# A change to a kernel

A Trainium2 kernel in raw Bass. Each change is traced through the code before it is run; then its result is given, and at the end why.

## The inputs

From the reference program:

~~~python
D_MODEL = 1024
BATCH = 1
SEQ = 256
DEPTH = 2
N_A = DEPTH // 2
N_B = DEPTH - N_A
N_DENSE = (DEPTH + 1) // 2
N_MOE = DEPTH // 2
LA_HEADS = 8
LA_DK = 128
LA_DV = 128
QK_W = LA_HEADS * LA_DK
V_W = LA_HEADS * LA_DV
QKV_W = 2 * QK_W + V_W
A_PROJ_W = QKV_W + V_W + 2 * LA_HEADS
CONV_W = 4
CHUNK = 64
SW_HEADS = 16
SW_KV_HEADS = 4
SW_GROUP = SW_HEADS // SW_KV_HEADS
SW_HD = 64
Q_W = SW_HEADS * SW_HD
KV_W = SW_KV_HEADS * SW_HD
WINDOW = 128
BLOCK = 128
N_BUCKETS = 32
MAX_DIST = 128
D_FF = 3584
N_EXPERTS = 8
TOP_K = 2
EPS = 1e-6
NEG_INF = -1e30
kernel_name = "yoco_gdn_swa_sink_moe"
_drawn_inputs = setup_inputs
def setup_inputs(seed: int = 0) -> dict:
    key = jax.random.key(seed)
    ks = iter(jax.random.split(key, 32))
    D = D_MODEL
    def nrm(shape, scale):
        return jax.random.normal(next(ks), shape, jnp.float32) * scale
    def gain(shape):
        return 1.0 + nrm(shape, 0.02)
    x = nrm((BATCH, SEQ, D), 1.0)
    a_norm = gain((N_A, D))
    a_w_in = nrm((N_A, D, A_PROJ_W), D ** -0.5)
    a_conv = nrm((N_A, CONV_W, QKV_W), CONV_W ** -0.5)
    a_log_decay = jnp.log(jax.random.uniform(next(ks), (N_A, LA_HEADS), jnp.float32, 1.0, 16.0))
    dt = jnp.exp(jax.random.uniform(next(ks), (N_A, LA_HEADS), jnp.float32,
                                    math.log(1e-3), math.log(1e-1)))
    a_dt_bias = dt + jnp.log(-jnp.expm1(-dt))
    a_out_norm = gain((N_A, LA_DV))
    a_w_out = nrm((N_A, V_W, D), V_W ** -0.5)
    kv_norm = gain((D,))
    kv_w = nrm((D, 2 * KV_W), D ** -0.5)
    k_norm = gain((SW_HD,))
    b_norm = gain((N_B, D))
    b_w_q = nrm((N_B, D, Q_W), D ** -0.5)
    q_norm = gain((N_B, SW_HD))
    b_sinks = nrm((N_B, SW_HEADS), 1.0)
    b_w_o = nrm((N_B, Q_W, D), Q_W ** -0.5)
    rel_bias = nrm((N_BUCKETS, SW_HEADS), 0.5)
    ffn_norm = gain((DEPTH, D))
    dense_w_gate = nrm((N_DENSE, D, D_FF), D ** -0.5)
    dense_w_up = nrm((N_DENSE, D, D_FF), D ** -0.5)
    dense_w_down = nrm((N_DENSE, D_FF, D), D_FF ** -0.5)
    moe_router = nrm((N_MOE, D, N_EXPERTS), D ** -0.5)
    moe_w_gate = nrm((N_MOE, N_EXPERTS, D, D_FF), D ** -0.5)
    moe_w_up = nrm((N_MOE, N_EXPERTS, D, D_FF), D ** -0.5)
    moe_w_down = nrm((N_MOE, N_EXPERTS, D_FF, D), D_FF ** -0.5)
    return {"x": x, "a_norm": a_norm, "a_w_in": a_w_in, "a_conv": a_conv,
            "a_log_decay": a_log_decay, "a_dt_bias": a_dt_bias, "a_out_norm": a_out_norm,
            "a_w_out": a_w_out, "kv_norm": kv_norm, "kv_w": kv_w, "k_norm": k_norm,
            "b_norm": b_norm, "b_w_q": b_w_q, "q_norm": q_norm, "b_sinks": b_sinks,
            "b_w_o": b_w_o, "rel_bias": rel_bias, "ffn_norm": ffn_norm,
            "dense_w_gate": dense_w_gate, "dense_w_up": dense_w_up, "dense_w_down": dense_w_down,
            "moe_router": moe_router, "moe_w_gate": moe_w_gate, "moe_w_up": moe_w_up,
            "moe_w_down": moe_w_down}
def setup_inputs(seed=0):
    import zlib
    import numpy as np
    out = dict(_drawn_inputs(seed))
    spreads = {}
    factors = {'k_norm': 4.7, 'b_norm': 5.383, 'q_norm': 8.0, 'b_sinks': 22.081}
    for name, (base, spread) in spreads.items():
        noise = np.random.default_rng([zlib.crc32(name.encode()), seed]).standard_normal(out[name].shape)
        drawn = base * np.exp(spread * noise) if base else spread * noise
        out[name] = __import__('jax').numpy.asarray(drawn.astype(out[name].dtype))
    for name, factor in factors.items():
        out[name] = (out[name] * factor).astype(out[name].dtype)
    return out
~~~

## The kernel

This version passes the check below. Parts that the changes do not touch are left out, as marked.

~~~python
from contextlib import ExitStack
import concourse.bass as bass
from concourse import mybir
import numpy as np
F32 = mybir.dt.float32
F32R = mybir.dt.float32r
I32 = mybir.dt.int32
U32 = mybir.dt.uint32
ALU = mybir.AluOpType
ACT = mybir.ActivationFunctionType
AX = mybir.AxisListType.X
P = 128
D = 1024
KT = D // P
S = 256
TT = S // P
HEADS = 8
QKV = 3 * D
CH = 64
NCH = S // CH
UN = TT * HEADS
SW_HEADS, SW_KV, HD = 16, 4, 64
FF = 3584
FS = 512
NSL = FF // FS
EXPERTS = 8
WIN = 128
NWIN = -(-S // WIN)
ITEMS = NWIN * EXPERTS
SLOTS = 7
UNITS = 3 * NSL
HALVES = 2 * UNITS
NHB = 6
POWERS_Q = 9
AHEAD = NHB - 1
EPS = 1e-6
NEG = -1e30
N_BUCKETS, MAX_DIST = 32, 128
FL = 384
U_IN, U_OUT, U_FF = 0, 8, 10
U_KV = U_FF + 3 * NSL
U_Q, U_O = U_KV + 1, U_KV + 3
U_MOE = U_KV + 5
def g_unit(j):
    return 0 if j == 0 else 3 * j - 1
def d_unit(j):
    return 3 * j + 4 if j < NSL - 1 else 3 * NSL - 1
def ffn_sequence():
    seq = {}
    for j in range(NSL):
        seq[g_unit(j)] = ("gate", j)
        seq[g_unit(j) + 1] = ("up", j)
        seq[d_unit(j)] = ("down", j)
    return [seq[i] for i in range(3 * NSL)]
def constants():
    i = np.arange(P)
    same = (i[:, None] // CH) == (i[None, :] // CH)
    c = {
# ... lines 59 to 64 left out
        "iota_win": np.tile(np.arange(WIN), (P, 1)),
        "iota_item": np.tile(np.arange(ITEMS) // EXPERTS * WIN, (P, 1)),
        "neg_half": np.full((P, 32), -0.5),
        "iota8": np.tile(np.arange(EXPERTS), (P, 1)),
# ... lines 69 to 89 left out
    for col in range(FL):
        if ok[col]:
            table[bucket[col], col] = 1.0
        else:
            table[N_BUCKETS, col] = NEG
    return main, at, levels, table
def build(nc, x, a_norm, a_w_in, a_conv, a_log_decay, a_dt_bias, a_out_norm, a_w_out, kv_norm, kv_w,
# ... lines 97 to 99 left out
    NC_MAIN = c_main.shape[1]
    NLEV = c_levels.shape[1] // P
    with ExitStack() as ctx:
        def sb(name, shape, dt=F32):
            return ctx.enter_context(nc.sbuf_tensor(name, shape, dt))
        def sem(name):
            return ctx.enter_context(nc.semaphore(name))
# ... lines 107 to 109 left out
        BS = TT * D
# ... lines 111 to 119 left out
        HS_R, HNT_R, CBUF_R, ZBUF_R, XBUF_R = 0, 1, 2, 5, 6
# ... lines 121 to 128 left out
        bk = [ctx.enter_context(nc.psum_tensor(f"bank{i}", [P, 512], F32)) for i in range(8)]
        bias_dram = nc.dram_tensor("bias_table", (SW_HEADS, FL), F32, kind="Internal")
        def C(name, rows=P):
            a, b = at[name]
            return cst[0:rows, a:b]
        ident, ones = C("ident"), C("ones")
        def as_units(ap):
            return ap.rearrange("p (u d) -> p u d", d=P)
        def blocks(ap):
            if len(ap.shape) == 3:
                return ap.rearrange("p k (n t) -> p (k n) t", t=P)
            return ap.rearrange("p (n t) -> p n t", t=P)
        def as_kt(ap):
            return ap.rearrange("p (k t) -> p k t", t=S)
        HNT = as_kt(hnT[:, :])
        HS = hs[:, :].rearrange("p (t d) -> p t d", d=D)
        CONV = cbuf[:, :, :].rearrange("p b (m t) -> p (b m) t", t=S)
        ZT = as_kt(zbuf[:, :])
        R = [as_units(ring[:, 3 + i // 2, 4 * (i % 2):4 * (i % 2) + 4, :].rearrange("p k f -> p (k f)"))
             for i in range(8)]
        X = [as_units(xbuf[:, i, :]) for i in range(4)]
        CB = [as_units(cbuf[:, i, :]) for i in range(3)]
        HSU = as_units(hs[:, :])
        XSQ = xbuf[:, 0, :].rearrange("p (t d) -> p t d", d=D)
        LEV = hnT[:, 0:NLEV * P].rearrange("p (l c) -> p l c", c=P)
# ... lines 154 to 157 left out
        def sm(a, n):
            return small[:, a:a + n]
        DXH = as_kt(bufs_r[ZBUF_R][:, :])
        DXL = as_kt(bufs_r[HNT_R][:, :])
        DHT = [bufs_r[XBUF_R + b][:, :].rearrange("p (z i t) -> p z i t", z=2, i=4) for b in range(2)]
        DSG, DPR = (xbuf[:, 3, i * 4 * S:(i + 1) * 4 * S].rearrange("p (b t) -> p b t", b=4) for i in range(2))
        DHB = [bufs_r[i][:, :] for i in (CBUF_R, CBUF_R + 1, CBUF_R + 2, HS_R)]
        KVW = SW_KV * HD
        RBW = xbuf[0:N_BUCKETS + 1, 2, 0:SW_HEADS]
        RBT = xbuf[0:N_BUCKETS + 1, 2, SW_HEADS:SW_HEADS + FL]
        KVNT = as_kt(xbuf[:, 2, :])
        KVT = zbuf[:, 0:D].rearrange("p (t n) -> p t n", t=TT)
        KD = zbuf[:, D:2 * D].rearrange("p (t g d) -> p t g d", t=TT, g=SW_KV)
        KTD = hnT[:, 0:SW_KV * S].rearrange("p (g t) -> p g t", t=S)
        KSQ = cbuf[:, 2, 0:TT * KVW].rearrange("p (t n) -> p t n", t=TT)
        QSQ = cbuf[:, 0, :].rearrange("p (t n) -> p t n", t=TT)
        QTOK = xbuf[:, 3, :].rearrange("p (t n) -> p t n", t=TT)
        QT = as_kt(cbuf[:, 1, :])
        PR = [cbuf[:, b, :].rearrange("p (a k) -> p a k", a=8) for b in (2, 0)]
        PTR = hs[:, :].rearrange("p (b a q) -> p b a q", b=2, a=8)
        BIAS = xbuf[:, 0:2, :].rearrange("p b (a k) -> p (b a) k", k=S)
        OTOK = xbuf[:, 2, :].rearrange("p (t n) -> p t n", t=TT)
        OT = as_kt(xbuf[:, 3, :])
        PT_FILLS = [0, 2, 4, 8, 12]
        ROUTER = small[:, 280:344].rearrange("p (k n) -> p k n", n=EXPERTS)
        MASK = sm(160, 16).rearrange("p (t e) -> p t e", e=EXPERTS)
        POS, GATE = (small[:, 344 + i * TT * ITEMS:344 + (i + 1) * TT * ITEMS].rearrange("p (t e) -> p t e", t=TT)
                     for i in range(2))
        XF = xbuf[:, 0, KT * WIN:2 * KT * WIN].rearrange("p (k s) -> p k s", s=WIN)
        XH, XL = (bufs_r[XBUF_R][:, i * KT * WIN:(i + 1) * KT * WIN].rearrange("p (k s) -> p k s", s=WIN)
                  for i in range(2))
        MHT = bufs_r[XBUF_R + 1][:, 0:16 * WIN].rearrange("p (b z i s) -> p b z i s", b=2, z=2, i=4)
        MSG, MPR = xbuf[:, 2, 0:FS], xbuf[:, 2, FS:2 * FS]
        OE = [bufs_r[XBUF_R + 2][:, 0:D],
              bufs_r[XBUF_R + 1][:, 8 * WIN:8 * WIN + D]]
        GSLOT = small[:, 344 + 2 * TT * ITEMS:345 + 2 * TT * ITEMS]
        PICK, PICKW = (xbuf[:, 2, D + i * TT * WIN:D + (i + 1) * TT * WIN].rearrange("p (t s) -> p t s", t=TT)
                       for i in range(2))
        PICKT = bufs_r[XBUF_R + 2][:, D + 2 * TT * WIN:D + 2 * TT * WIN + S]
        HB = [bufs_r[i][:, :] for i in (CBUF_R, CBUF_R + 1, CBUF_R + 2, ZBUF_R, HNT_R, XBUF_R + 3)]
        EARLY = 4
        GA_FF0, GA_FF1, GA_KV, GA_B = 8, 16, 24, 32
        G_ON, G_Q, G_K = 40, 41, 42
        NORMS = [[(HNT, 0)], [(HNT, GA_FF0)], [(KVNT, GA_KV), (HNT, GA_B)], [(HNT, GA_FF1)]]
# ... lines 202 to 215 left out
            sem(n) for n in ("b_ready", "u_ready", "t_tp", "t_ready", "y_mm", "y_ready", "z_mm"))
        uw_mm, uw_ready = sem("uw_mm"), sem("uw_ready")
        ws_mm, vn_ready, ks_mm, st_ready, o_mm, o_raw, o_norm, o_tp, og_ready = (
            sem(n) for n in ("ws_mm", "vn_ready", "ks_mm", "st_ready", "o_mm", "o_raw", "o_norm", "o_tp", "og_ready"))
        wo_mm, dx_high, dx_low, d_wh, d_wl, d_used, d_out, sg_ready, pr_ready, hh_ready, ht_ready = (
            sem(n) for n in ("wo_mm", "dx_high", "dx_low", "d_wh", "d_wl", "d_used", "d_out", "sg_ready", "pr_ready",
                             "hh_ready", "ht_ready"))
        rb_one = sem("rb_one")
        rb_in, tb_mm, tb_ready, tb_out, bias_in = (sem(n) for n in ("rb_in", "tb_mm", "tb_ready", "tb_out", "bias_in"))
        kv_mm, q_mm, kvq_raw, k_scaled, rq_mm, rq_flipped, kt_tp, kt_ready, qt_tp, qt_ready = (
            sem(n) for n in ("kv_mm", "q_mm", "kvq_raw", "k_scaled", "rq_mm", "rq_flipped",
                            "kt_tp", "kt_ready", "qt_tp", "qt_ready"))
        sc_mm, sc_ready, mx_ready, ex_ready, pt_tp, pt_ready, av_mm, av_ready = (
            sem(n) for n in ("sc_mm", "sc_ready", "mx_ready", "ex_ready", "pt_tp", "pt_ready", "av_mm", "av_ready"))
        ot_tp, ot_ready, ao_mm = sem("ot_tp"), sem("ot_ready"), sem("ao_mm")
        rt_in, rt_mm, rt_ev, rt_ea, mask_ready, pos_mm, route_ready, flag_ready = (
            sem(n) for n in ("rt_in", "rt_mm", "rt_ev", "rt_ea", "mask_ready", "pos_mm", "route_ready", "flag_ready"))
        m_pick, m_gx, m_xf, m_xh, m_x, m_pt, m_pte = (
            sem(n) for n in ("m_pick", "m_gx", "m_xf", "m_xh", "m_x", "m_pt", "m_pte"))
        m_wh, m_wl, m_used = sem("m_wh"), sem("m_wl"), sem("m_used")
        m_sg, m_pr, m_tp, m_th, m_ht, m_oe, m_ol, m_y, m_h = (
            sem(n) for n in ("m_sg", "m_pr", "m_tp", "m_th", "m_ht", "m_oe", "m_ol", "m_y", "m_h"))
        stored = sem("stored")
        def cols(w, n):
            return w.rearrange("(k p) f -> p k f", p=P)[:, :, n * FS:(n + 1) * FS]
        def rows(w, n):
            return w[n * FS:(n + 1) * FS, :].rearrange("(i p) f -> p i f", p=P)
        def static_units():
            u = [("c", cols(a_w_in[0], n)) for n in range(8)]
            u += [("c", cols(a_w_out[0], n)) for n in range(2)]
            w = {"gate": dense_w_gate[0], "up": dense_w_up[0], "down": dense_w_down[0]}
            u += [("r", rows(w[k], j)) if k == "down" else ("c", cols(w[k], j)) for k, j in ffn_sequence()]
            u += [("c", cols(kv_w, 0))]
            u += [("c", cols(b_w_q[0], n)) for n in range(2)]
            u += [("c", cols(b_w_o[0], n)) for n in range(2)]
            return u
        def released(n):
            if n < U_OUT:
                return proj_mm, 2 * (n + 1)
            if n < U_FF:
                return wo_mm, 2 * (n - U_OUT + 1)
            if n < U_KV:
                return (d_used, 2 * (n - U_FF + 1)) if n < U_KV - 1 else (d_out, 4)
            if n < U_Q:
                return kv_mm, TT
            if n < U_O:
                return q_mm, TT * (n - U_Q + 1)
            return ao_mm, TT * (n - U_O + 1)
        def slot_c(s):
            return ring[:, s, :, :]
        def slot_r(s):
            return ring[:, s, :, :].rearrange("p k f -> p (k f)").rearrange("p (i f) -> p i f", f=D)
        def landed(eng, n):
            eng.wait_ge(slot_full[n % SLOTS], 16 * (n // SLOTS + 1))
        moe_w = {"gate": moe_w_gate[0], "up": moe_w_up[0], "down": moe_w_down[0]}
        def moe_src(kind, j, e):
            w = moe_w[kind][bass.ds(e, 1)]
            if kind == "down":
                return w[:, j * FS:(j + 1) * FS, :].rearrange("a (i p) f -> p (a i) f", p=P)
            return w.rearrange("a (k p) f -> p (a k) f", p=P)[:, :, j * FS:(j + 1) * FS]
        def moe_landed(eng, item, u):
            n = U_MOE + u
            eng.wait_ge(slot_full[n % SLOTS], 16 * (n // SLOTS + 1) + 16 * (UNITS // SLOTS) * item)
        def half_words(m, base):
            return ring[:, (base + m // 2) % SLOTS, 4 * (m % 2):4 * (m % 2) + 4, :].rearrange("p k f -> p (k f)")
        def half_low(m, base):
            return ring_r[(base + m // 2) % SLOTS][:, (m % 2) * BS:(m % 2 + 1) * BS]
        def g_half(j):
            return 2 * g_unit(j)
        def hidden_at(j, last):
            return HALVES - 3 if last and j == NSL - 1 else 6 * j + 5
        def t_half(j):
            return 6 * j + 5 if j < NSL - 1 else HALVES - 4
        def load(eng, kind, src, s):
            dst = slot_r(s) if kind == "r" else slot_c(s)
            eng.dma_start(dst, src).then_inc(slot_full[s], 16)
        block = ctx.enter_context(nc.Block())
        @block.sync
        def _(sp):
            units = static_units()
            sp.dma_start(h[:, :, :], x[0].rearrange("(t p) d -> p t d", p=P)).then_inc(x_in, 16)
            sp.dma_start(cst[:, :], c_main).then_inc(cst_in, 16)
            sp.dma_start(rows1, a_conv[0].rearrange("j (m p) -> (j m) p", p=P)).then_inc(par_in, 16)
            for r0, r1, src in ((0, KT, a_norm), (GA_FF0, GA_FF0 + 2 * KT, ffn_norm)):
                sp.dma_start(rows2[r0:r1, :], src.rearrange("l (m p) -> (l m) p", p=P)).then_inc(par_in, 16)
            for r0, src in ((GA_KV, kv_norm), (GA_B, b_norm[0])):
                sp.dma_start(rows2[r0:r0 + KT, :], src.rearrange("(m p) -> m p", p=P)).then_inc(par_in, 16)
            for n, (kind, src) in enumerate(units):
                if n == 1:
                    for c0, row in ((0, a_dt_bias), (8, a_log_decay), (16, b_sinks)):
                        sp.dma_start(bcv[:, c0:c0 + row.shape[1]], row[0].partition_broadcast(P)).then_inc(ba_in, 16)
                    sp.dma_start(wba, a_w_in[0].rearrange("(k p) f -> p k f", p=P)[:, :, QKV + D:QKV + D + 16]
                                 ).then_inc(ba_in, 16)
                if n >= SLOTS:
                    sp.wait_ge(*released(n - SLOTS))
                if n == U_FF:
                    sp.wait_ge(og_ready, 4)
                load(sp, kind, src, n % SLOTS)
            def expert_item(item, e, first):
                for u, (kind, j) in enumerate(ffn_sequence()):
                    n = U_MOE + u
                    if u < SLOTS and first:
                        sp.wait_ge(*released(n - SLOTS))
                    else:
                        sp.wait_ge(m_used, HALVES * item + 2 * (u - SLOTS + 1))
                    load(sp, "r" if kind == "down" else "c", moe_src(kind, j, e), n % SLOTS)
            expert_item(0, 0, True)
            with sp.Fori(1, EXPERTS) as e:
                expert_item(e, e, False)
            sp.wait_ge(flag_ready, 1)
            more = sp.value_load(flag[0:1, 0:1], min_val=0, max_val=S)
            with sp.If(more > WIN):
                with sp.Fori(1, NWIN) as w:
                    with sp.Fori(0, EXPERTS) as e:
                        expert_item(w * EXPERTS + e, e, False)
                sp.wait_ge(m_h, TT * 2 * ITEMS)
            for n in range(2):
                sp.wait_ge(m_h, TT * 2 * EXPERTS - TT * (1 - n))
                c = slice(n * FS, (n + 1) * FS)
                sp.dma_start(out[0].rearrange("(t p) d -> p t d", p=P)[:, :, c], h[:, :, c]).then_inc(stored, 16)
            sp.wait_ge(stored, 32)
        @block.gpsimd
        def _(pool):
            pool.dma_start(rows2[G_ON:G_ON + 1, :], a_out_norm).then_inc(prow_in, 16)
            for r0, src in ((G_Q, q_norm), (G_K, k_norm.rearrange("(a d) -> a d", a=1))):
                for half in range(2):
                    pool.dma_start(rows2[r0:r0 + 1, half * HD:(half + 1) * HD], src).then_inc(prow_in, 16)
            powers = [0]
            def power(ap):
                powers[0] += 1
                pool.wait_ge(pow_in, powers[0])
                pool.tensor_tensor(ap, ap, C("neg_half")[:, 0:ap.shape[1]], ALU.pow).then_inc(pow_out, 1)
            pool.wait_ge(cst_in, 16)
            power(sm(192, TT))
            power(sm(200, UN))
            power(sm(264, UN))
            pool.wait_ge(proj_mm, 16)
            pool.dma_start(hnT[:, 0:NLEV * P], c_levels).then_inc(lev_in, 16)
            for t in range(TT):
                power(sm(200 + t * HEADS, HEADS))
            pool.wait_ge(og_ready, 4)
# ... lines 357 to 374 left out
        def _(pe):
            def transpose(o, i, k=P):
                return pe.transpose(o, i, C("ident", k)[:, 0:k])
            def norm(n):
                pe.wait_ge(hs_ready, TT * (n + 1))
                for b in range(4):
                    for c in (2 * b, 2 * b + 1):
                        for t in range(TT):
                            m = transpose(bk[4 + b][:, (c % 2) * S + t * P:(c % 2) * S + (t + 1) * P],
                                          HS[:, t, c * P:(c + 1) * P])
                    m.then_inc(tp_ready, 1)
                if n != 1:
                    pe.wait_ge(hn_ready, 4 * (n + 1))
# ... lines 388 to 399 left out
            def project(f):
                u = f // 2
                if f % 2 == 0:
                    landed(pe, U_IN + u)
                if 4 <= f:
                    pe.wait_ge(conv_done, min(f - 3, 12))
                for q in range(2):
                    c0 = (2 * (f % 2) + q) * P
                    for k in range(KT):
                        m = pe.matmul(bk[f % 4][:, q * S:(q + 1) * S], slot_c(u % SLOTS)[:, k, c0:c0 + P],
                                      HNT[:, k, :], start=k == 0, stop=k == KT - 1)
                m.then_inc(proj_mm, 1)
# ... lines 412 to 438 left out
            for f in range(12):
                src, g = (R[3], R[4], R[0])[f // 4], f % 4
                if f >= 4:
                    pe.wait_ge(back_a, f - 3)
                pe.wait_ge(scaled, g + 1 if f < 8 else g + 5)
                for i in range(4):
                    m = transpose(bk[g][:, i * P:(i + 1) * P], src[:, 4 * g + i, :])
# ... lines 446 to 459 left out
            def turn(lv):
                for g in range(4):
                    pe.wait_ge(u_ready, 4 * lv + g + 1)
                    if lv == 0:
                        pe.wait_ge(attn_ready, g + 1)
                    for u in range(4 * g, 4 * g + 4):
                        m = transpose(bk[g][:, (u % 4) * P:(u % 4 + 1) * P], R[3][:, u, :])
                    m.then_inc(t_tp, 1)
# ... lines 468 to 538 left out
            norm(1)
            for m in range(HALVES):
                kind, j = ffn_sequence()[m // 2]
                pe.wait_ge(d_wl, m + 1)
                low, high = half_low(m, U_FF), DHB[m % 4]
                if kind == "down":
                    if m % 2 == 0:
                        pe.wait_ge(ht_ready, 4 * (j + 1))
                    for t in range(TT):
                        for n in range(2):
                            for i2 in range(2):
# ... lines 550 to 552 left out
                                o = bk[2 * t + n][:, :]
                                pe.matmul(o, hh, low[:, c], start=j == 0 and i == 0, stop=False)
                                pe.matmul(o, hl, high[:, c], start=False, stop=False)
                                ins = pe.matmul(o, hh, high[:, c], start=False, stop=j == NSL - 1 and i == 3)
                            if m == HALVES - 1:
                                ins.then_inc(d_out, 1)
                    if m == HALVES - 1:
                        continue
                else:
                    q = kind == "up"
                    for i in range(4):
                        if kind == "gate" and m % 2 == 0 and j > 0:
                            pe.wait_ge(pr_ready, 4 * (j - 1) + i + 1)
                        o = bk[4 + i][:, q * S:(q + 1) * S]
                        for k4 in range(4):
                            k = 4 * (m % 2) + k4
                            if m < 2 and i == 0 and k % 2 == 0:
                                pe.wait_ge(dx_low, k // 2 + 1)
                            c = slice(k4 * FS + i * P, k4 * FS + (i + 1) * P)
# ... lines 572 to 599 left out
            for b in range(4):
                pe.wait_ge(kvq_raw, 4 if b < 2 else 6)
                for c in (2 * b, 2 * b + 1):
                    for t in range(TT):
# ... lines 604 to 608 left out
            def scores(b):
                n, hb = b // 2, b % 2
                k0, kw = (0, P) if n == 0 else (0, 2 * P)
                if b >= 1:
                    pe.wait_ge(sc_ready, b)
# ... lines 614 to 682 left out
            def gather(item):
                pe.wait_ge(m_pick, item + 1)
                for q in range(2):
                    for c in range(4 * q, 4 * q + 4):
                        for t in range(TT):
                            m = pe.matmul(bk[4 + q][:, (c % 4) * WIN:(c % 4 + 1) * WIN], HS[:, t, c * P:(c + 1) * P],
                                          PICK[:, t, :], start=t == 0, stop=t == TT - 1)
                    m.then_inc(m_gx, 1)
            def gather_pick(item):
                pe.wait_ge(m_pick, item + 1)
                for t in range(TT):
                    transpose(bk[7][0:WIN, t * P:(t + 1) * P], PICK[:, t, :])
                for t in range(TT):
                    m = pe.matmul(bk[7][0:WIN, S:S + 1], PICKW[:, t, :], ones[:, 0:1], start=t == 0, stop=t == TT - 1)
                m.then_inc(m_pt, 1)
            def combine(item, last):
                pe.wait_ge(m_pte, item + 1)
                pe.wait_ge(m_ht, NSL * item + NSL)
                for n in range(2):
                    pe.wait_ge(m_ol, 2 * item + n + 1)
                    if n == 1 and not last:
                        pe.wait_ge(m_xf, 2 * (item + 1) + 2)
                    for t in range(TT):
                        for z in range(2):
                            ins = pe.matmul(bk[6 - 2 * n + t][:, :], PICKT[0:WIN, t * P:(t + 1) * P],
                                            OE[z][0:WIN, n * FS:(n + 1) * FS], start=z == 0, stop=z == 1)
                        ins.then_inc(m_y, 1)
            def expert(item, pending=False, last=False):
                zeroth = isinstance(item, int) and item == 0
                pe.wait_ge(m_x, 2 * item + 2)
                for m in range(HALVES):
                    kind, j = ffn_sequence()[m // 2]
                    pe.wait_ge(m_wl, HALVES * item + m + 1)
                    low = half_low(m, U_MOE)
                    high = HB[m % NHB]
                    if kind == "down":
                        if m % 2 == 0:
                            pe.wait_ge(m_ht, NSL * item + j + 1)
                        if j == 0 and m % 2 == 0 and not zeroth:
                            pe.wait_ge(m_ol, 2 * item)
                        for i2 in range(2):
                            i = 2 * (m % 2) + i2
                            hh, hl = (MHT[:, j % 2, z, i, :] for z in range(2))
                            for n in range(2):
                                c = slice(i2 * D + n * FS, i2 * D + (n + 1) * FS)
                                o = bk[n][0:WIN, :]
                                pe.matmul(o, hh, low[:, c], start=j == 0 and i == 0, stop=False)
                                pe.matmul(o, hl, high[:, c], start=False, stop=False)
                                ins = pe.matmul(o, hh, high[:, c], start=False, stop=j == NSL - 1 and i == 3)
                    else:
                        o = bk[2 + 2 * (j % 2) + (kind == "up")][0:WIN, :]
                        if kind == "gate" and m % 2 == 0:
                            if not (zeroth and j < 2):
                                pe.wait_ge(m_pr, NSL * item + j - 1)
                            if j == 1 and not zeroth:
                                pe.wait_ge(m_h, 4 * item)
                        for k4 in range(4):
# ... lines 740 to 745 left out
                    ins.then_inc(m_used, 1)
                    if m == 1 and pending:
                        combine(item - 1, False)
                    if m == 2 and pending:
                        pe.wait_ge(m_h, 4 * item - 2)
                        gather_pick(item)
                    if m == HALVES - 5 and not last:
                        pe.wait_ge(m_pr, NSL * item + NSL - 1)
                        gather(item + 1)
                    for j in range(NSL):
                        if t_half(j) == m:
                            pe.wait_ge(m_pr, NSL * item + j + 1)
                            if j == 0 and not zeroth:
                                pe.wait_ge(m_h, 4 * item)
                            elif j > 0:
                                pe.wait_ge(m_ht, NSL * item + j)
                            for i in range(4):
                                ins = transpose(bk[6][:, i * WIN:(i + 1) * WIN], MPR[0:WIN, i * P:(i + 1) * P], WIN)
# ... lines 764 to 781 left out
        def _(act):
            count = [0]
            def then(ins):
                count[0] += 1
                ins.then_inc(a_seq, 1)
                act.wait_ge(a_seq, count[0])
            def norm(n):
                for b in (1, 3):
                    act.wait_ge(tp_ready, 4 * n + b + 1)
                    for dst, g0 in NORMS[n]:
                        for c in (2 * b, 2 * b + 1):
                            last = act.activation(dst[:, c, :], bk[4 + b][:, (c % 2) * S:(c % 2 + 1) * S], ACT.Copy,
                                                  scale=gcol[:, g0 + c:g0 + c + 1])
                    last.then_inc(hn_ready, 1)
# ... lines 796 to 817 left out
            def z_out(f):
                act.wait_ge(proj_mm, f + 1)
                act.activation(ZT[:, 2 * (f - 12):2 * (f - 12) + 2, :],
                               bk[f % 4][:, :].rearrange("p (m t) -> p m t", t=S), ACT.Silu).then_inc(z_done, 1)
# ... lines 822 to 851 left out
            for f in range(8):
                g = f // 2
                act.wait_ge(uw_mm, f + 1)
                dst, b = (HSU, 4 + g) if f % 2 == 0 else (CB[0], g)
                act.activation(dst[:, 4 * g:4 * g + 4, :], bk[b][:, :].rearrange("p (u c) -> p u c", c=P),
                               ACT.Copy).then_inc(uw_ready, 1)
# ... lines 858 to 864 left out
            def dense_high(m):
                if m % 2 == 0:
                    landed(act, U_FF + m // 2)
                if m == 3:
                    act.wait_ge(tp_ready, 8)
                if m >= 4:
                    act.wait_ge(d_used, m - 3)
                act.activation(DHB[m % 4], half_words(m, U_FF), ACT.Copy).then_inc(d_wh, 1)
# ... lines 873 to 876 left out
            for b in range(4):
                act.activation(DXH[:, 2 * b:2 * b + 2, :], HNT[:, 2 * b:2 * b + 2, :], ACT.Copy).then_inc(dx_high, 1)
            for m in range(3, HALVES):
                dense_high(m)
                for j in range(NSL):
                    if m == g_half(j) + 6:
                        act.wait_ge(d_used, g_half(j) + 4)
# ... lines 884 to 903 left out
                act.activation(KTD[:, 2 * b:2 * b + 2, :], bk[6 + b][:, :].rearrange("p (g t) -> p g t", t=S), ACT.Copy,
                               scale=gcol[:, G_K:G_K + 1]).then_inc(kt_ready, 1)
            for b in range(4):
                n = b // 2
                kw = (n + 1) * P
                act.wait_ge(mx_ready, b + 1)
                for a in range(8):
                    act.activation(PR[b % 2][:, a, 0:kw], PR[b % 2][:, a, 0:kw], ACT.Exp,
                                   bias=sm(80 + a, 1), accum_out=sm(96 + 8 * (b % 2) + a, 1))
                act.activation(sm(112 + 8 * (b % 2), 8), sm(88, 8), ACT.Exp).then_inc(ex_ready, 1)
                for f in range(PT_FILLS[b], PT_FILLS[b + 1]):
                    kb, q = (f - PT_FILLS[b]) // 2, f % 2
                    act.wait_ge(pt_tp, f + 1)
                    if f == PT_FILLS[b] and b >= 1:
                        act.wait_ge(av_mm, b)
                    act.activation(PTR[:, kb, 4 * q:4 * q + 4, :], bk[4 + q][:, :].rearrange("p (u c) -> p u c", c=P),
                                   ACT.Copy).then_inc(pt_ready, 1)
            for b in (1, 3):
                act.wait_ge(ot_tp, b + 1)
                act.activation(blocks(OT[:, 2 * b:2 * b + 2, :])[:, :, ::-1], blocks(bk[b][:, :]),
                               ACT.Copy).then_inc(ot_ready, 1)
            def high_w(item, m, first=False):
                if m % 2 == 0:
                    moe_landed(act, item, m // 2)
                if not (first and m < NHB):
                    act.wait_ge(m_used, HALVES * item + m - NHB + 1)
                act.activation(HB[m % NHB], half_words(m, U_MOE), ACT.Copy).then_inc(m_wh, 1)
            for m in range(EARLY):
                high_w(0, m, True)
            norm(3)
            act.wait_ge(rt_ev, 1)
            act.activation(sm(2, 2), sm(0, 2), ACT.Exp).then_inc(rt_ea, 1)
            def high_x(item):
                for q in range(2):
                    act.wait_ge(m_xf, 2 * item + q + 1)
                    act.activation(XH[:, 4 * q:4 * q + 4, :], XF[:, 4 * q:4 * q + 4, :], ACT.Copy
                                   ).then_inc(m_xh, 1)
            def high_h(item, j):
                act.wait_ge(m_tp, NSL * item + j + 1)
                if j >= 2:
                    act.wait_ge(m_used, HALVES * item + 2 * d_unit(j - 2) + 2)
                act.activation(MHT[:, j % 2, 0, :, :], bk[6][:, 0:4 * WIN].rearrange("p (i s) -> p i s", i=4), ACT.Copy
                               ).then_inc(m_th, 1)
            def pick_t(item, first=False):
                act.wait_ge(m_pt, item + 1)
                if not first:
                    act.wait_ge(m_y, 4 * item)
                act.activation(GSLOT[0:WIN, :], bk[7][0:WIN, S:S + 1], ACT.Copy)
                act.activation(PICKT[0:WIN, :], bk[7][0:WIN, 0:S], ACT.Copy).then_inc(m_pte, 1)
            def start(item, first=False):
                high_x(item)
                pick_t(item, first)
                for m in range(EARLY if first else 0, AHEAD):
                    high_w(item, m, first)
            def expert(item, first=False, last=False, pending=False):
                for m in range(AHEAD, HALVES + AHEAD):
                    if m < HALVES:
                        high_w(item, m, first)
                    elif not last:
                        high_w(item + 1, m - HALVES)
                    if m == AHEAD + 3 and pending:
                        pick_t(item)
                    for j in range(NSL):
                        if m == hidden_at(j, last):
                            act.wait_ge(m_used, HALVES * item + g_half(j) + 2)
                            if j == 0 and not first:
                                act.wait_ge(m_y, 4 * item)
                            elif j > 0:
                                act.wait_ge(m_pr, NSL * item + j)
                            act.activation(MSG[0:WIN, :], bk[2 + 2 * (j % 2)][0:WIN, :], ACT.Silu).then_inc(m_sg, 1)
                        if m == 6 * j + 8 and j < NSL - 1:
                            high_h(item, j)
                    if m == HALVES + 1 and not last:
                        high_x(item + 1)
                    if m == HALVES + 2:
                        high_h(item, NSL - 1)
                act.wait_ge(m_used, HALVES * item + HALVES)
                act.wait_ge(m_pte, item + 1)
                for n in range(2):
                    act.activation(OE[0][0:WIN, n * FS:(n + 1) * FS], bk[n][0:WIN, :], ACT.Copy,
                                   scale=GSLOT[0:WIN, :]).then_inc(m_oe, 1)
            act.wait_ge(rt_mm, 1)
            start(0, first=True)
            expert(0, first=True)
            with act.Fori(1, EXPERTS - 1) as e:
                expert(e, pending=True)
            expert(EXPERTS - 1, last=True, pending=True)
            act.wait_ge(flag_ready, 1)
            more = act.value_load(flag[0:1, 0:1], min_val=0, max_val=S)
            with act.If(more > WIN):
                with act.Fori(EXPERTS, ITEMS) as e:
                    start(e)
                    expert(e, last=True)
        @block.vector
        def _(dve):
            count = [0]
            powers = [0]
            def then(ins):
                count[0] += 1
                ins.then_inc(v_seq, 1)
                dve.wait_ge(v_seq, count[0])
            def bc(ap, n):
                return ap.unsqueeze(2).to_broadcast([P, ap.shape[1], n])
            def over(ap, m):
                return ap.unsqueeze(1).to_broadcast([P, m, ap.shape[1]])
            def power_start(ap, eps):
                powers[0] += 1
                dve.tensor_scalar(ap, ap, float(eps), None, ALU.add).then_inc(pow_in, 1)
            def power(ap, eps):
                power_start(ap, eps)
                dve.wait_ge(pow_out, powers[0])
            def squares(t, sq=HS):
                return dve.tensor_tensor_reduce(out=sq[:, t, :], in0=h[:, t, :], in1=h[:, t, :], scale=1.0, scalar=0.0,
                                                op0=ALU.mult, op1=ALU.add, accum_out=sm(192 + t, 1))
            def norm_in(n, last):
                then(last)
                power(sm(192, TT), D * EPS)
                if n == 0:
                    dve.wait_ge(par_t, 1)
                for t in range(TT):
                    dve.tensor_scalar(HS[:, t, :], h[:, t, :], sm(192 + t, 1), float(D) ** 0.5, ALU.mult, ALU.mult
                                      ).then_inc(hs_ready, 1)
            def norm_out(n):
                for b in (0, 2):
                    dve.wait_ge(tp_ready, 4 * n + b + 1)
                    for dst, g0 in NORMS[n]:
                        for c in (2 * b, 2 * b + 1):
                            last = dve.tensor_scalar(dst[:, c, :], bk[4 + b][:, (c % 2) * S:(c % 2 + 1) * S],
                                                     gcol[:, g0 + c:g0 + c + 1], None, ALU.mult)
                    last.then_inc(hn_ready, 1)
            def add_to_h(b, t, n):
                hh = h[:, t, n * FS:(n + 1) * FS]
                return dve.tensor_tensor(hh, hh, bk[b][:, :], ALU.add)
            dve.wait_ge(x_in, 16)
            for t in range(TT):
                last = squares(t, sq=XSQ)
            norm_in(0, last)
            dve.wait_ge(par_t, 1)
            dve.tensor_copy(cw[:, :], bk[0][:, 0:96])
            dve.tensor_copy(gcol[:, :], bk[0][:, 128:171]).then_inc(gcol_ready, 1)
            dve.wait_ge(gcol_ready, 1)
# ... lines 1045 to 1047 left out
            def u2(a):
                return sm(a, UN).rearrange("p (t h) -> p t h", h=HEADS)
# ... lines 1050 to 1160 left out
            for i in range(NCH):
# ... lines 1162 to 1169 left out
                if i < NCH - 1:
                    for b in range(2):
# ... lines 1172 to 1175 left out
                        for hh in range(4 * b, 4 * b + 4):
                            c0 = (hh % 4) * P
                            if i == 0:
                                last = dve.tensor_copy(state[:, hh, :], src[:, c0:c0 + P])
                            else:
                                last = dve.scalar_tensor_tensor(
                                    out=state[:, hh, :], in0=state[:, hh, :],
# ... lines 1183 to 1205 left out
            def dense_low(m):
                dve.wait_ge(d_wh, m + 1)
                dve.tensor_tensor(half_low(m, U_FF), half_words(m, U_FF), DHB[m % 4], ALU.subtract).then_inc(d_wl, 1)
# ... lines 1209 to 1219 left out
            for b in range(4):
                dve.wait_ge(dx_high, b + 1)
                kk = slice(2 * b, 2 * b + 2)
                dve.tensor_tensor(DXL[:, kk, :], HNT[:, kk, :], DXH[:, kk, :], ALU.subtract).then_inc(dx_low, 1)
            for m in range(3, HALVES):
                dense_low(m)
                for j in range(NSL):
                    if m == g_half(j) + 6:
                        for i in range(4):
# ... lines 1229 to 1237 left out
            for t in range(TT):
# ... lines 1239 to 1242 left out
                if t == 0:
                    dve.wait_ge(d_used, HALVES - 1)
                last = squares(t)
            norm_in(2, last)
# ... lines 1247 to 1317 left out
            def low_w(item, m):
                dve.wait_ge(m_wh, HALVES * item + m + 1)
                dve.tensor_tensor(half_low(m, U_MOE), half_words(m, U_MOE), HB[m % NHB], ALU.subtract).then_inc(m_wl, 1)
            for m in range(EARLY):
# ... lines 1322 to 1357 left out
            for t in range(TT):
                last = dve.scalar_tensor_tensor(out=GATE[:, t, 0:EXPERTS], in0=hot[:, 1, t, :], scalar=sm(6 + t, 1),
                                                in1=GATE[:, t, 0:EXPERTS], op0=ALU.mult, op1=ALU.add)
            then(last)
            dve.wait_ge(pos_mm, 1)
            pos = sm(144, 16).rearrange("p (t e) -> p t e", e=EXPERTS)
            dve.reduce_max(sm(8, 1), bk[1][:, 16:24], AX)
            then(dve.tensor_scalar(sm(144, 16), bk[1][:, 0:16], 1.0, None, ALU.add))
            dve.tensor_copy(flag[0:1, 0:1], small[0:1, 8:9])
            then(dve.tensor_tensor(pos, pos, MASK, ALU.mult))
            then(dve.tensor_scalar(sm(144, 16), sm(144, 16), -1.0, None, ALU.add))
            base = C("iota_item").rearrange("p (w e) -> p w e", e=EXPERTS)
            for t in range(TT):
                for w in range(NWIN):
                    last = dve.tensor_tensor(POS[:, t, w * EXPERTS:(w + 1) * EXPERTS], pos[:, t, :], base[:, w, :],
                                             ALU.subtract)
                    if w:
                        last = dve.tensor_copy(GATE[:, t, w * EXPERTS:(w + 1) * EXPERTS], GATE[:, t, 0:EXPERTS])
            last.then_inc(flag_ready, 1)
            dve.wait_ge(flag_ready, 1)
            def pick(item):
                for t in range(TT):
                    dve.tensor_scalar(PICK[:, t, :], C("iota_win"), POS[:, t, bass.ds(item, 1)], None, ALU.is_equal)
                    last = dve.tensor_scalar(PICKW[:, t, :], C("iota_win"), POS[:, t, bass.ds(item, 1)],
                                             GATE[:, t, bass.ds(item, 1)], ALU.is_equal, ALU.mult)
                last.then_inc(m_pick, 1)
            def gathered(item):
                for q in range(2):
                    dve.wait_ge(m_gx, 2 * item + q + 1)
                    dve.tensor_tensor(XF[:, 4 * q:4 * q + 4, :],
                                      bk[4 + q][:, 0:4 * WIN].rearrange("p (c s) -> p c s", s=WIN),
                                      bc(gcol[:, GA_FF1 + 4 * q:GA_FF1 + 4 * q + 4], WIN), ALU.mult).then_inc(m_xf, 1)
            def low_x(item, q):
                dve.wait_ge(m_xh, 2 * item + q + 1)
                cs = slice(4 * q, 4 * q + 4)
                dve.tensor_tensor(XL[:, cs, :], XF[:, cs, :], XH[:, cs, :], ALU.subtract).then_inc(m_x, 1)
            def hidden(item, j):
                dve.wait_ge(m_sg, NSL * item + j + 1)
                if j > 0:
                    dve.wait_ge(m_tp, NSL * item + j)
                dve.wait_ge(m_used, HALVES * item + g_half(j) + 4)
                dve.tensor_tensor(MPR[0:WIN, :], MSG[0:WIN, :], bk[3 + 2 * (j % 2)][0:WIN, :], ALU.mult
                                  ).then_inc(m_pr, 1)
            def low_h(item, j):
                dve.wait_ge(m_th, NSL * item + j + 1)
                dve.tensor_tensor(MHT[:, j % 2, 1, :, :], bk[6][:, 0:4 * WIN].rearrange("p (i s) -> p i s", i=4),
                                  MHT[:, j % 2, 0, :, :], ALU.subtract).then_inc(m_ht, 1)
            def start(item, first=False):
                pick(item)
                gathered(item)
                for q in range(2):
                    low_x(item, q)
                for m in range(EARLY if first else 0, AHEAD):
                    low_w(item, m)
            def combined(item):
                for n in range(2):
                    for t in range(TT):
                        dve.wait_ge(m_y, 4 * item + 2 * n + t + 1)
                        add_to_h(6 - 2 * n + t, t, n).then_inc(m_h, 1)
            def expert(item, last=False, pending=False):
                for m in range(AHEAD, HALVES + AHEAD):
                    if m < HALVES:
                        low_w(item, m)
                    elif not last:
                        low_w(item + 1, m - HALVES)
                    if m == AHEAD and pending:
                        combined(item - 1)
                    for j in range(NSL):
                        if m == hidden_at(j, last):
                            hidden(item, j)
                        if m == 6 * j + 8 and j < NSL - 1:
                            low_h(item, j)
                    if m == HALVES // 2 and not last:
                        dve.wait_ge(m_pt, item + 1)
                        pick(item + 1)
                    if m == HALVES - 1 and not last:
                        gathered(item + 1)
                    if m == HALVES + 1:
                        if not last:
                            for q in range(2):
                                low_x(item + 1, q)
                        low_h(item, NSL - 1)
                for n in range(2):
                    dve.wait_ge(m_oe, 2 * item + n + 1)
                    c = slice(n * FS, (n + 1) * FS)
                    dve.scalar_tensor_tensor(out=OE[1][0:WIN, c], in0=bk[n][0:WIN, :], scalar=GSLOT[0:WIN, :],
                                             in1=OE[0][0:WIN, c], op0=ALU.mult, op1=ALU.subtract).then_inc(m_ol, 1)
                if last:
                    combined(item)
            start(0, first=True)
            expert(0)
            with dve.Fori(1, EXPERTS - 1) as e:
                expert(e, pending=True)
            expert(EXPERTS - 1, last=True, pending=True)
            more = dve.value_load(flag[0:1, 0:1], min_val=0, max_val=S)
            with dve.If(more > WIN):
                with dve.Fori(EXPERTS, ITEMS) as e:
                    start(e)
                    expert(e, last=True)
_INS = ["x", "a_norm", "a_w_in", "a_conv", "a_log_decay", "a_dt_bias", "a_out_norm", "a_w_out", "kv_norm", "kv_w",
        "k_norm", "b_norm", "b_w_q", "q_norm", "b_sinks", "b_w_o", "rel_bias", "ffn_norm", "dense_w_gate",
        "dense_w_up", "dense_w_down", "moe_router", "moe_w_gate", "moe_w_up", "moe_w_down"]
def kernel(**inputs):
    import numpy as _np
    import concourse.bacc as _bacc
    from concourse import mybir as _mybir
    from concourse.bass_utils import run_bass_kernel_spmd as _run
    nc = _bacc.Bacc("TRN2", target_bir_lowering=False, num_devices=1)
    main, at, levels, table = constants()
    arrays = {f"in_{n}": _np.ascontiguousarray(inputs[n]) for n in _INS}
    arrays.update(c_main=main, c_levels=levels, c_table=table)
    args = [nc.dram_tensor(n, a.shape, _mybir.dt.from_np(a.dtype), kind="ExternalInput").ap()
            for n, a in arrays.items()]
    out = nc.dram_tensor("out_dram", (1, S, D), _mybir.dt.float32, kind="ExternalOutput").ap()
    build(nc, *args, out, at)
    r = _run(nc, [arrays], core_ids=[0])
    return r.results[0]["out_dram"]
~~~

## The check

Each version is built for the chip and then run in the instruction-level simulator with its race detector on. The run must end, and the outputs must be finite and agree with the reference within bounds. A version can fail by a data race, a semaphore race, a deadlock, NaN or inf, wrong values, a read of memory that it has not written, or a refusal by the build. The simulator fills memory that was never written with NaN and refuses most reads of bytes that still belong to an earlier tile.

## Change 1, to the kernel above

~~~diff
--- before.py
+++ after.py
@@ -283,7 +283,7 @@
         def g_half(j):
             return 2 * g_unit(j)
         def hidden_at(j, last):
-            return HALVES - 3 if last and j == NSL - 1 else 6 * j + 5
+            return HALVES - 3 if last and j == NSL - 1 else 6 * j + 4
         def t_half(j):
             return 6 * j + 5 if j < NSL - 1 else HALVES - 4
         def load(eng, kind, src, s):
~~~

### Trace

1. One hunk. `hidden_at(j, last)` returns `6 * j + 4` instead of `6 * j + 5`, except for the last expert's `j == NSL - 1`, which stays at `HALVES - 3`. It sets the loop trip at which ScalarE issues the Silu into `MSG` (`m_sg`) and VectorE issues `hidden` into `MPR` (`m_pr`), reading PSUM banks 2 to 5. No shape, buffer or semaphore target changes.

2. Constants: `FF = 3584`, `FS = 512`, so `NSL = 7`, `UNITS = 21`, `HALVES = 42`, `NHB = 6`, `AHEAD = 5`. Old values for j = 0, 1, 3, 6 are 5, 11, 23, 41. New ones are 4, 10, 22, 40, and still 39 for the last j of a last item.

3. Which trips exist? Both `expert` functions loop `for m in range(AHEAD, HALVES + AHEAD)`, which is m = 5 to 46. The test is `if m == hidden_at(j, last)`. For j = 1 the value 10 is in range, for j = 3 the value 22, for j = 6 the value 40 or 39. For j = 0 the value 4 lies below 5, so no trip matches. Trips 0 to 4 are handled by `start`, which holds only `high_w` and `low_w`, or by the previous item's tail through `high_w(item + 1, m - HALVES)`; neither calls the Silu or `hidden`. So slice 0 has no Silu and no `hidden`, on either engine, in any item.

4. Does something else raise `m_pr` for slice 0? The printed increments are `.then_inc(m_sg, 1)` after the Silu and `.then_inc(m_pr, 1)` in `hidden`, and both sit behind the same test. Parts of the TensorE `expert` are left out. The printed TensorE lines only wait on `m_pr`, and the printed VectorE `hidden` writes `MPR`, so the count depends on `hidden` alone in what is visible.

5. TensorE, item 0. `ffn_sequence` gives units gate 0, up 0, gate 1, up 1, down 0, since `g_unit(1) = 2` and `d_unit(0) = 4`. Halves m = 0 to 3 are slice 0's gate and up; m = 4 and 5 are gate 1. At m = 4 the guard `not (zeroth and j < 2)` is false, so no `m_pr` wait arises there, and `not zeroth` skips the `m_h` wait. Each half waits for `m_wl >= m + 1`: low words 0 to 4 come from the early work and `start`, and the sixth from trip m = 5. After m = 5, `m_used` is 6. Then `t_half(0) = 5` matches and `pe.wait_ge(m_pr, NSL * item + j + 1)` asks for `m_pr >= 1`, with `m_pr` at 0.

6. ScalarE, item 0. At m = 5, `high_w` needs `m_used >= 0`; m = 6 needs 1; m = 7 needs 2; m = 8 needs 3. All are met by the six halves finished. At m = 8, `6 * j + 8` equals 8 for j = 0, so `high_h(0, 0)` waits for `m_tp >= 1`. That count comes from slice 0's transpose, which TensorE issues only behind its `m_pr` wait. ScalarE stops there, before trip 10.

7. VectorE, item 0. Trips 5 to 8 run `low_w` after `m_wh` reaches 6 to 9, all supplied by ScalarE. At m = 8, `low_h(0, 0)` waits for `m_th >= 1`, raised only by the `high_h` on which ScalarE is stuck. VectorE therefore never reaches trip 10, where its first `hidden` (j = 1) stands.

8. Could trip 10 rescue it if the queues got there? For j = 1 ScalarE has `act.wait_ge(m_pr, NSL * item + j)`, again `m_pr >= 1`, and VectorE's j = 1 call waits for `m_sg >= 2`. Neither count could start, so that route closes too.

9. The sync engine: `expert_item` waits for `m_used >= 2 * (u - 6)`. Unit 9 needs 6 and passes; unit 10 needs 8 and waits, as TensorE halted at 6. It increments nothing the others await.

10. Is anything met before this? The stage before the experts does not call `hidden_at`, and its code is unchanged. The first four halves of item 0 keep their order too. The moved trips for j of 1 and above lie behind the stall, so their narrower spacing is never executed.

11. Weighing: the cycle is TensorE on `m_pr`, ScalarE on `m_tp`, VectorE on `m_th`, and it holds on every schedule because the slice 0 producer was dropped at emission. No race is visible ahead of it. The forecast is a deadlock in the first expert.

Verdict before the run: it deadlocks (chance of passing: 2 in 100).

### Result

The version deadlocked.

~~~text
DeadlockException: Deadlock detected!
simulate(): machine quiescent with 45 timeline(s) still parked — deadlock:
  core 0 I-167: parked on SemWait { wait: SyncWait { sync_type: semaphore, id: 217, ant_name: Some("m_used"), wait_mode: sem_ge_imm, wait_value: Some(8), wait_reg: None }, receive_overhead_ns: 0 }
  core 0 I-3805: parked on SemWait { wait: SyncWait { sync_type: semaphore, id: 219, ant_name: Some("m_pr"), wait_mode: sem_ge_imm, wait_value: Some(1), wait_reg: None }, receive_overhead_ns: 29 }
~~~

## Trying a fix

Step 3 found it: `hidden_at(0, last)` is 4, below the first trip `AHEAD` = 5. The message shows two of 45 parked timelines: `m_pr` 1 is TensorE's in step 5, `m_used` 8 the sync engine's in step 9. Slice 0 needs trip 5; later slices can keep theirs.

~~~diff
--- before.py
+++ after.py
@@ -284,5 +284,5 @@
             return 2 * g_unit(j)
         def hidden_at(j, last):
-            return HALVES - 3 if last and j == NSL - 1 else 6 * j + 4
+            return HALVES - 3 if last and j == NSL - 1 else max(AHEAD, 6 * j + 4)
         def t_half(j):
             return 6 * j + 5 if j < NSL - 1 else HALVES - 4
~~~

Slice 0 gets its Silu and `hidden` back at trip 5. For j of 1 and above, trip `6 * j + 4` needs `m_used` 6j, then 6j + 2, and `m_tp` j; TensorE reaches these with weights up to half 6j + 1 and `hidden` of slice j - 1. Down halves of slice j - 1 start only at 6j + 2. The waits on `m_pr`, `m_tp` and `m_used` still guard `MSG`, `MPR` and the banks. The remaining risk lies in left-out lines. Chance of passing: 95 in 100.

The patched version passed the check.

The run confirms the patch; the patched version was not run on a chip. It cures the fault: slice 0's Silu and `hidden` are emitted again. It gives up the earlier trip for slice 0 alone, and the other trips that the change moved stay moved. "Slice 0 needs trip 5" is too strict: 5 is the earliest trip in the loop, and by the printed waits 6, 7 or 8 would serve too; in trip 8 the Silu and `hidden` would still be issued ahead of `high_h` and `low_h`.

## Why change 1 failed

The rule comes from the code: an action keyed to a trip number is issued only if the loop has that trip. Before the change, `6 * j + 5` gave slice 0 exactly `AHEAD`, the first trip of both `expert` loops, so there was no margin below it. On a chip the same waits would stand in the engines' streams with no producer, so the kernel would hang there too (not run); the Trainium skill, in "Debugging Trainium Hangs", names an unsatisfiable set of semaphore waits as a usual cause of a hang.

The trace in hindsight. The forecast was right, and the conclusion of step 3, with step 5, decided it; step 9 only accounts for the sync engine's wait in the message. One detail of step 3 is false: `start` does not hold only `high_w` and `low_w`, since it also calls `high_x`, `pick_t`, `pick`, `gathered` and `low_x`, and for item 0 the trips 0 to 3 run in the `for m in range(EARLY)` loops before it. None of these calls issues the Silu or `hidden`, so the step's conclusion stands. Steps 4 and 6 rested partly on left-out lines: that nothing unseen raises `m_pr`, and that `m_tp` follows the blocked transposes. The failing run settles the first, since `m_pr` never reached 1; its message does not name an `m_tp` wait. The patched version passed with the other moved trips kept, so the narrower spacing that step 10 left unexecuted holds in the simulator.

To carry over. When a schedule formula that a loop compares with its trip number is shifted, evaluate it at the first and last index against the loop's range. A value outside the range silently drops the instruction and its semaphore increment, while waits on other engines remain.
